# A change to a kernel

A Trainium2 kernel in raw Bass. Each change is traced through the code before it is run; then its result is given, and at the end why.

## The inputs

From the reference program:

~~~python
D_MODEL = 2048
BATCH = 1
SEQ = 256
DEPTH = 2
DEC_BATCH = 8
DEC_SEQ = 8
PAST_LEN = 2048
PAGE_SIZE = 128
M_HEADS = 8
M_DQK = D_MODEL // (2 * M_HEADS)
M_DV = D_MODEL // M_HEADS
M_CHUNK = 64
GATE_CAP = 15.0
H_DK = 128
H_HEADS = D_MODEL // H_DK
H_DV = D_MODEL // H_HEADS
H_FDIM = H_HEADS * H_DK
H_CHUNK = 32
FF_DIM = -(-8 * D_MODEL // (3 * 256)) * 256
N_MLSTM = (DEPTH + 1) // 2
N_HGRN = DEPTH // 2
M_IN = 2 * M_HEADS * M_DQK + 2 * M_HEADS * M_DV + 2 * M_HEADS
H_IN = 2 * H_FDIM + 2 * H_HEADS * H_DV
EPS = 1e-6
kernel_name = 'hybrid_mlstm_hgrn2_step'
_drawn_inputs = setup_inputs
def setup_inputs(seed: int = 0) -> dict:
    key = jax.random.key(seed)
    ks = jax.random.split(key, 24)
    nrm = jax.random.normal
    f32 = jnp.float32
    return {
        'x_prompt': nrm(ks[0], (BATCH, SEQ, D_MODEL), f32),
        'x_sample': nrm(ks[1], (DEC_BATCH, DEC_SEQ, D_MODEL), f32),
        'state_mlstm_C': 0.5 * nrm(ks[2], (N_MLSTM, DEC_BATCH, M_HEADS, M_DQK, M_DV), f32),
        'state_mlstm_n': jnp.abs(nrm(ks[3], (N_MLSTM, DEC_BATCH, M_HEADS, M_DQK), f32)),
        'state_mlstm_m': nrm(ks[4], (N_MLSTM, DEC_BATCH, M_HEADS), f32),
        'state_hgrn_S': 0.5 * nrm(ks[5], (N_HGRN, DEC_BATCH, H_HEADS, H_DK, H_DV), f32),
        'norm_mix_g': 1.0 + 0.02 * nrm(ks[6], (DEPTH, D_MODEL), f32),
        'norm_ffn_g': 1.0 + 0.02 * nrm(ks[7], (DEPTH, D_MODEL), f32),
        'norm_final_g': 1.0 + 0.02 * nrm(ks[8], (D_MODEL,), f32),
        'mlstm_w_in': nrm(ks[9], (N_MLSTM, D_MODEL, M_IN), f32) * D_MODEL ** -0.5,
        'mlstm_b_gates': jnp.concatenate([0.1 * nrm(ks[10], (N_MLSTM, M_HEADS), f32),
                                          3.0 + 3.0 * jax.random.uniform(ks[11], (N_MLSTM, M_HEADS), f32)], axis=-1),
        'mlstm_head_norm_g': 1.0 + 0.02 * nrm(ks[12], (N_MLSTM, M_HEADS * M_DV), f32),
        'mlstm_w_out': nrm(ks[13], (N_MLSTM, M_HEADS * M_DV, D_MODEL), f32) * (M_HEADS * M_DV) ** -0.5,
        'hgrn_w_in': nrm(ks[14], (N_HGRN, D_MODEL, H_IN), f32) * D_MODEL ** -0.5,
        'hgrn_lower_bounds': 0.1 * nrm(ks[15], (DEPTH, H_FDIM), f32),
        'hgrn_g_norm_g': 1.0 + 0.02 * nrm(ks[16], (N_HGRN, H_HEADS * H_DV), f32),
        'hgrn_w_out': nrm(ks[17], (N_HGRN, H_HEADS * H_DV, D_MODEL), f32) * (H_HEADS * H_DV) ** -0.5,
        'ffn_w_up': nrm(ks[18], (DEPTH, D_MODEL, 2 * FF_DIM), f32) * D_MODEL ** -0.5,
        'ffn_w_down': nrm(ks[19], (DEPTH, FF_DIM, D_MODEL), f32) * FF_DIM ** -0.5,
    }
def setup_inputs(seed=0):
    import zlib
    import numpy as np
    out = dict(_drawn_inputs(seed))
    spreads = {}
    factors = {'norm_final_g': 8.181,
     'mlstm_head_norm_g': 3.888,
     'hgrn_g_norm_g': 21.439,
     'norm_ffn_g': 2.93}
    for name, (base, spread) in spreads.items():
        noise = np.random.default_rng([zlib.crc32(name.encode()), seed]).standard_normal(out[name].shape)
        drawn = base * np.exp(spread * noise) if base else spread * noise
        out[name] = __import__('jax').numpy.asarray(drawn.astype(out[name].dtype))
    for name, factor in factors.items():
        out[name] = (out[name] * factor).astype(out[name].dtype)
    return out
~~~

## The kernel

This version passes the check below. Parts that the changes do not touch are left out, as marked.

~~~python
from contextlib import ExitStack
import concourse.bass as bass
from concourse import mybir
P = 128
D = 2048
KT = D // P
TP = 256
NB, TB = 8, 8
TS = NB * TB
T = TP + TS
ROW_GROUPS = 4
TW = T + TS
MH, MDV = 8, 256
# ... lines 14 to 20 left out
QK_SCALE = float(P) ** -0.5
# ... lines 22 to 27 left out
EXP_LN_SET = "natural_log_exp_and_others"
class Phase:
    def __init__(self, name, base, iters, per, k, ring, raw_before, weights, rows, columns, banks=2):
        self.name, self.base, self.iters, self.per, self.k = name, base, iters, per, k
# ... lines 32 to 34 left out
        self.end = base + iters * per
# ... lines 36 to 57 left out
def plan(w_m_in, w_m_out, w_h_in, w_h_out, w_up, w_down):
    phases, raw = [], [0, 0, 0, 0]
    def add(name, iters, per, k, weights, row0, columns, ring=4, banks=2):
# ... lines 61 to 73 left out
        for g, (first, n) in enumerate(GROUPS):
# ... lines 75 to 86 left out
def need(engine, semaphore, value):
    if not isinstance(value, int) or value > 0:
        engine.wait_ge(semaphore, value)
def trunk(nc, x_prompt, x_sample, C_in, n_in, m_in, S_in, norm_mix_g, norm_ffn_g, norm_final_g,
# ... lines 91 to 96 left out
    with ExitStack() as ctx:
        ctx.enter_context(nc.allow_non_contiguous_dma(reason="64 stabilisers and 16 biases, one word each"))
        def sb(name, shape, dt=F32):
            return ctx.enter_context(nc.sbuf_tensor(name, shape, dt))
        def sem(name):
            return ctx.enter_context(nc.semaphore(name))
        x = sb("x", [P, KT, T])
        h_hi = sb("h_hi", [P, KT, T], F32R)
        h_lo = sb("h_lo", [P, KT, T], F32R)
        g_hi = sb("g_hi", [P, KT, T], F32R)
        g_lo = sb("g_lo", [P, KT, T], F32R)
        raw = sb("raw", [P, 4, KT * P])
        w_hi = sb("w_hi", [P, 2, KT * P], F32R)
        w_lo = sb("w_lo", [P, 2, KT * P], F32R)
        ident = sb("ident", [P, P])
        ones = sb("ones", [P, P])
# ... lines 113 to 119 left out
        gains = sb("gains", [P, 7 * KT])
# ... lines 121 to 169 left out
        carve = Carve()
        x_tok = carve(3, D)
        vec_rows = carve(P, parts=7 * KT)
        bound_rows = carve(P, parts=2 * KT)
        n_rows = carve(P, parts=TS)
        wg_raw = carve(KT, 2 * MH)
        sumsq = carve(T)
        square = carve(2, T)
        bound_cols = carve(4, KT)
# ... lines 179 to 185 stand in the diff
        row_a, row_w = carve(TW), carve(TW)
        sum_restart, max_restart = carve(T), carve(T)
        rows8 = carve(NROWS, parts=MH)
        carve = Carve()
# ... lines 190 to 204 left out
        carve = Carve()
# ... lines 206 to 220 left out
        S = carve(NB, P)
# ... lines 222 to 228 left out
        carve = Carve()
        fa, f_sig, f_full = carve(2, T), carve(2, T), carve(2, T)
        fu = carve(T)
        carve = Carve()
        y_tok = carve(3, D)
        y_T = carve(2, T)
        y_end = carve.at
        assert y_end <= ARENA - (TP + P + TS)
        bank = [ctx.enter_context(nc.psum_tensor(f"bank{i}", [P, 512], F32)) for i in range(8)]
        MX = bank[2:8]
        I_TURNED, K_TURNED, OLD = bank[2][:, 0:3 * P], bank[3][:, 0:3 * P], bank[7][:, 2 * P:3 * P]
# ... lines 240 to 253 stand in the diff
        raw_landed = [sem(f"raw_landed{i}") for i in range(4)]
# ... lines 255 to 269 stand in the diff
        rows_turned, rows_kept, m_stored = sem("rows_turned"), sem("rows_kept"), sem("m_stored")
        x_done, x_hi_done, x_sq_done, x_lo_done = sem("x_done"), sem("x_hi_done"), sem("x_sq_done"), sem("x_lo_done")
        sumsq_ready, sum_done, rstd_ready = sem("sumsq_ready"), sem("sum_done"), sem("rstd_ready")
        m_row, m_turned, m_kept, m_expo, m_weights = sem("m_row"), sem("m_turned"), sem("m_kept"), sem("m_expo"), sem("m_weights")
        m_den, m_ratio, m_oturned = sem("m_den"), sem("m_ratio"), sem("m_oturned")
        m_wk, m_vturned, m_vkept, m_qw = sem("m_wk"), sem("m_vturned"), sem("m_vkept"), sem("m_qw")
        m_scores, m_att, m_num, m_hs = sem("m_scores"), sem("m_att"), sem("m_num"), sem("m_hs")
        m_sq, m_sig, m_rstd, m_gated = sem("m_sq"), sem("m_sig"), sem("m_rstd"), sem("m_gated")
        m_new0, m_new1, m_vhalf = sem("m_new0"), sem("m_new1"), sem("m_vhalf")
        m_Cp, m_C0, m_C1 = sem("m_Cp"), sem("m_C0"), sem("m_C1")
        C_landed, C_stored = sem("C_landed"), sem("C_stored")
        n_turned, n_done, n_stored = sem("n_turned"), sem("n_done"), sem("n_stored")
        g_gsig, g_scaled = sem("g_gsig"), sem("g_scaled")
        g_fsig, g_f, g_logf = sem("g_fsig"), sem("g_f"), sem("g_logf")
        g_sums, g_exps = sem("g_sums"), sem("g_exps")
        g_diff, g_pairexp = [sem(f"g_diff{i}") for i in range(3)], [sem(f"g_pairexp{i}") for i in range(3)]
        g_pair, g_keys, g_turned, g_levels = sem("g_pair"), sem("g_keys"), sem("g_turned"), sem("g_levels")
        g_ikept, g_kkept, g_ihalf, g_o, g_rstd, g_oturned = (sem("g_" + n) for n in ("ikept", "kkept", "ihalf", "o", "rstd", "oturned"))
        g_Sp = sem("g_Sp")
        g_S, g_full, g_hi_done, g_gated = sem("g_S"), sem("g_full"), sem("g_hi_done"), sem("g_gated")
        S_landed, S_stored = sem("S_landed"), sem("S_stored")
        f_a, f_sig_done, f_hidden = sem("f_a"), sem("f_sig_done"), sem("f_hidden")
        y_gained, y_turned, y_kept = sem("y_gained"), sem("y_turned"), sem("y_kept")
        y_scaled_dve, y_scaled_act, y_stored = sem("y_scaled_dve"), sem("y_scaled_act"), sem("y_stored")
        def apart(engine):
            engine.sem_inc(passed, 1)
        def load_first(sp, ph, s):
            sp.wait_ge(lo_done, 2 * (ph.base + s - 2))
            shape = 2 if ph.small(s) else ph.blocks(s)
            sp.dma_start(raw[:, ph.slot(s), 0:ph.blocks(s) * P].rearrange("p (k m) -> p k m", k=shape),
                         ph.source(s)).then_inc(raw_landed[ph.slot(s)], 16)
        def load_tile(sp, ph, it, s):
            n = ph.base + it * ph.per + s
            base, step = ph.columns[s]
            column = base + it * step if isinstance(it, int) else sp.snap(base + it * step)
            freed = n - 3 + 1
            need(sp, lo_done, 2 * freed if isinstance(it, int) else sp.snap(2 * freed))
            if not isinstance(it, int):
                apart(sp)
            sp.dma_start(raw[:, s % ph.ring, 0:ph.k * P].rearrange("p (k m) -> p k m", k=ph.k),
                         ph.rows[:, :, bass.ds(column, P)]).then_inc(raw_landed[s % ph.ring], 16)
        def half_of(ph, s, half):
            return slice(half * ph.blocks(s) * P // 2, (half + 1) * ph.blocks(s) * P // 2)
        def split_high(act, ph, it, s):
            n = ph.base + it * ph.per + s
            act.wait_ge(raw_landed[ph.slot(s)], ph.landed(it, s) * 16)
            need(act, gemm_done, n - 1)
# ... lines 317 to 325 stand in the diff
                                  w_hi[:, s % 2, part].bitcast(F32), ALU.subtract).then_inc(lo_done, 1)
        def product_steps(pe, ph, s, ks, hi, lo, before_k=None, b=None):
            out = bank[s % ph.banks if b is None else b][:, 0:T]
            for k in ks:
                if before_k:
                    before_k(k)
                tile_hi = w_hi[:, s % 2, k * P:(k + 1) * P]
                tile_lo = w_lo[:, s % 2, k * P:(k + 1) * P]
                pe.matmul(out, tile_hi, hi[:, k, :], start=(k == 0), stop=False)
                pe.matmul(out, tile_hi, lo[:, k, :], start=False, stop=False)
                last = pe.matmul(out, tile_lo, hi[:, k, :], start=False, stop=(k == ph.blocks(s) - 1))
            return last
        def small_tile(pe, ph, s, outs):
            pe.wait_ge(lo_done, 2 * (ph.base + s + 1))
# ... lines 340 to 346 left out
            last.then_inc(gemm_done, 1)
        def products(pe, ph, it, s, hi, lo, before_k=None, b=None):
            n = ph.base + it * ph.per + s
            for half in range(2):
                pe.wait_ge(lo_done, 2 * n + half + 1)
                ks = range(half * ph.blocks(s) // 2, (half + 1) * ph.blocks(s) // 2)
                last = product_steps(pe, ph, s, ks, hi, lo, before_k, b)
            last.then_inc(gemm_done, 1)
        NORM_GAIN = (GAIN_MIX[0], GAIN_FFN[0], GAIN_MIX[1], GAIN_FFN[1], None)
        def x_tile_act(act, r, j, parity):
            act.wait_ge(x_done, r * KT + j + 1)
            apart(act)
            if NORM_GAIN[r] is not None:
                act.activation(h_hi[:, bass.ds(j, 1), :], x[:, bass.ds(j, 1), :], ACT.Copy,
                               scale=gains[:, bass.ds(NORM_GAIN[r] + j, 1)]).then_inc(x_hi_done, 1)
            need(act, sumsq_ready, r * KT + j - 1)
            apart(act)
            act.activation(square[:, parity, :], x[:, bass.ds(j, 1), :], ACT.Square).then_inc(x_sq_done, 1)
        def x_tile_dve(dve, r, j, parity, first):
            if NORM_GAIN[r] is not None:
                dve.wait_ge(x_hi_done, r * KT + j + 1)
                dve.scalar_tensor_tensor(h_lo[:, bass.ds(j, 1), :], x[:, bass.ds(j, 1), :],
                                         gains[:, bass.ds(NORM_GAIN[r] + j, 1)],
                                         h_hi[:, bass.ds(j, 1), :].bitcast(F32),
                                         ALU.mult, ALU.subtract).then_inc(x_lo_done, 1)
            dve.wait_ge(x_sq_done, r * KT + j + 1)
            if first:
                dve.tensor_scalar(sumsq, square[:, parity, :], 1.0, None, ALU.mult).then_inc(sumsq_ready, 1)
            else:
                dve.tensor_tensor(sumsq, sumsq, square[:, parity, :], ALU.add).then_inc(sumsq_ready, 1)
            dve.drain()
            if r == 4:
                need(dve, y_turned, j - 1)
                apart(dve)
                dve.tensor_scalar(y_T[:, parity:parity + 1, :], x[:, bass.ds(j, 1), :],
                                  gains[:, bass.ds(GAIN_FINAL + j, 1)], None, ALU.mult).then_inc(y_gained, 1)
        def norm_pe(pe, r):
# ... lines 384 to 390 stand in the diff
            act.drain()
            act.activation(rstd[:, :], rstd[:, :], ACT.Exp, scale=-0.5).then_inc(rstd_ready, 1)
        M_IN, M_OUT, H_IN, H_OUT = by_name["m_in"], by_name["m_out"], by_name["h_in"], by_name["h_out"]
        M_FIRST, H_FIRST = by_name["m_out_first"], by_name["h_out_first"]
# ... lines 395 to 397 left out
        def near_width(li):
            return 3 * 32 if li == len(LEVELS) or 2 * LEVELS[li] <= TB else 2 * 32
        x_sources = ((x_prompt[0, 0:P, :], P), (x_prompt[0, P:TP, :], P), (x_sample.rearrange("a b d -> (a b) d"), TS))
# ... lines 401 to 407 stand in the diff
            for ph in phases:
                if ph is M_FIRST or ph is H_FIRST:
                    for s in range(ph.per):
                        if ph is M_FIRST and ph.slot(s) == 3:
# ... lines 412 to 418 stand in the diff
                        for s in range(ph.per):
                            load_tile(sp, ph, it, s)
            for part in range(2):
                c = slice(part * D // 2, (part + 1) * D // 2)
                for b, (dst, n) in enumerate(((y_prompt[0, 0:P, :], P), (y_prompt[0, P:TP, :], P),
                                              (y_sample.rearrange("a b d -> (a b) d"), TS))):
                    if b == 1:
                        sp.wait_ge(y_scaled_act, part + 1)
                    else:
                        sp.wait_ge(y_scaled_dve, 2 * part + (1 if b == 0 else 2))
                    sp.dma_start(dst[:, c], y_tok[0:n, b, c]).then_inc(y_stored, 16)
            sp.wait_ge(y_stored, 96)
        @block.gpsimd
        def _(pool):
# ... lines 433 to 436 left out
            pool.affine_select(out=ident[:, :], in_=ones[:, :], pattern=[[-1, P]], compare_op=ALU.is_equal,
                               fill=0.0, base=0, channel_multiplier=1).then_inc(ones_ready, 1)
# ... lines 439 to 498 left out
            for j in range(1, ROW_GROUPS):
                pool.tensor_tensor(tree[:, :, 0:32], tree[:, :, 0:32], tree[:, :, 32 * j:32 * j + 32], ALU.add)
                pool.drain()
            for b in range(3):
                pool.tensor_copy(tree_mask[:, :, 32 * b:32 * b + 32], tree[:, :, 0:32])
            pool.drain()
# ... lines 505 to 511 stand in the diff
            pool.dma_start(m_out[0].rearrange("b h -> h b"), row_m[0:MH, TP + TB - 1:T:TB]).then_inc(m_stored, 16)
            pool.wait_ge(m_stored, 32)
            def store_C(h):
                pool.wait_ge(m_C1, h + 1)
                apart(pool)
                at = h
                pool.dma_start(C_dst[bass.ds(at, 1)], C).then_inc(C_stored, 16)
                pool.dma_start(C_prompt[0, 0, bass.ds(at, 1)], C_p).then_inc(C_stored, 16)
# ... lines 520 to 526 left out
            pool.dma_start(n_out[0].rearrange("b h c -> (b h) c"), n_stage[0:TS, :]).then_inc(n_stored, 16)
            pool.dma_start(n_prompt[0, 0], n_stage[TS:TS + MH, :]).then_inc(n_stored, 16)
            pool.wait_ge(n_stored, 32)
            pool.wait_ge(evac_done, H_IN.base + 1)
            pool.dma_start(S, S_src[0]).then_inc(S_landed, 16)
            def store_S(h):
                pool.wait_ge(g_S, h + 1)
                apart(pool)
                at = h
                pool.dma_start(S_dst[bass.ds(at, 1)], S).then_inc(S_stored, 16)
                pool.dma_start(S_prompt[0, 0, bass.ds(at, 1)], S_p).then_inc(S_stored, 16)
# ... lines 538 to 544 left out
        def _(act):
            for row, v in ((0, norm_mix_g.rearrange("l (k p) -> (l k) p", p=P)),
                           (2 * KT, norm_ffn_g.rearrange("l (k p) -> (l k) p", p=P)),
# ... lines 548 to 582 stand in the diff
                for p0 in (0, 32):
                    act.activation(t_gate[p0:p0 + MH], z_gate[p0:p0 + MH], ACT.Tanh, scale=1.0 / CAP,
                                   bias=gate_bias[p0:p0 + MH, 1:2])
                act.drain()
                act.preload_act_table_set(EXP_LN_SET)
                act.activation(t_gate[32:32 + MH], t_gate[32:32 + MH], ACT.Exp, scale=-CAP)
                act.drain()
                act.activation(t_gate[32:32 + MH], t_gate[32:32 + MH], ACT.Ln, bias=ones[32:32 + MH, 0:1]).then_inc(gates_capped, 1)
# ... lines 591 to 599 left out
                act.activation(rows_main[0:MH], rows8[:, 0:R_EM], ACT.Copy).then_inc(rows_hi, 1)
# ... lines 601 to 614 left out
            def m6(h):
# ... lines 616 to 622 left out
                act.activation(m_rs, m_rs, ACT.Exp, scale=-0.5).then_inc(m_rstd, 1)
                act.wait_ge(evac_done, M_IN.base + 6 * h + 6)
# ... lines 625 to 627 left out
            def m_body(it, before):
                for s in range(6):
                    split_high(act, M_IN, it, s)
# ... lines 631 to 633 left out
                        m7(before)
                    if s == 3:
                        m2(it)
# ... lines 637 to 643 stand in the diff
            split_high(act, M_IN, 0, 5)
            m4(0)
            with act.Fori(1, MH) as it:
                m_body(it, it - 1)
            def keep_y(j, parity):
# ... lines 649 to 651 left out
                at = j * P if isinstance(j, int) else act.snap(j * P)
                act.activation(y_tok[:, 0:2, bass.ds(at, P)], tile[:, 0:TP].rearrange("p (b c) -> p b c", b=2), ACT.Copy)
                act.activation(y_tok[0:TS, 2:3, bass.ds(at, P)],
                               tile[0:TS, TP:TP + P].rearrange("p (b c) -> p b c", b=1), ACT.Copy).then_inc(y_kept, 1)
            def x_phase(ph, r):
                first = ph.first_tile
# ... lines 658 to 719 left out
            def pair_exps(h, i):
                act.wait_ge(g_diff[i], h + 1)
                for u in range(2):
                    l = LEVELS[2 * i + u]
                    first, second = halves(pairs[2 * i + u], l)
# ... lines 725 to 809 left out
            act.wait_ge(sum_done, 5)
# ... lines 811 to 813 left out
            for p0, cols in ((P, slice(0, 2)), (TS, slice(2, 3))):
                last = act.activation(rstd_cols[0:p0, cols], rstd_cols[0:p0, cols], ACT.Exp, scale=-0.5)
            last.then_inc(rstd_ready, 1)
            keep_y(KT - 1, (KT - 1) % 2)
            act.drain()
            for part in range(2):
                c = slice(part * D // 2, (part + 1) * D // 2)
# ... lines 821 to 854 stand in the diff
                dve.drain()
                for v, fill in ((sum_restart, 0.0), (max_restart, -FAR)):
                    dve.memset(v[0:MH, 0:1], fill)
                    dve.memset(v[0:MH, TP:T:TB], fill)
# ... lines 859 to 864 stand in the diff
                dve.wait_ge(rstd_ready, 1)
                for p0 in (0, 32):
                    last = dve.tensor_tensor(z_gate[p0:p0 + MH], MX[0][p0:p0 + MH, 0:T], rstd[p0:p0 + MH, :], ALU.mult)
                last.then_inc(gates_scaled, 1)
                dve.drain()
                dve.tensor_tensor(bounds[:, 0, :], bound_cols[:, 2, :], bound_cols[:, 3, :], ALU.max)
                dve.drain()
# ... lines 872 to 881 stand in the diff
                dve.drain()
                dve.tensor_tensor_scan(row_b[0:MH], sum_restart[0:MH], row_w[0:MH, 0:T], 0.0, ALU.mult, ALU.add)
                dve.drain()
                dve.tensor_tensor(row_a[0:MH, 0:T], row_a[0:MH, 0:T], row_b[0:MH], ALU.subtract)
# ... lines 886 to 923 left out
            def keep_gate_columns():
# ... lines 925 to 928 left out
                dve.tensor_tensor(rows_main[32:32 + MH], rows8[:, 0:R_EM], rows_main[0:MH].bitcast(F32),
                                  ALU.subtract).then_inc(rows_ready, 1)
# ... lines 931 to 935 left out
            def evac_scaled(out, b, scale=None, cols=slice(0, T)):
                src = bank[b][:, cols]
                if scale is None:
                    return dve.tensor_tensor(out, src, rstd[:, cols], ALU.mult)
                return dve.scalar_tensor_tensor(out, src, scale, rstd[:, cols], ALU.mult, ALU.mult)
# ... lines 941 to 951 stand in the diff
                return v[:, bass.ds(h, 1)]
            def m1(h):
                need(dve, m_turned, h)
                dve.tensor_scalar(head_rows, ones[:, :], head_of_row[:, bass.ds(h, 1)], None, ALU.mult).then_inc(m_row, 1)
            def m2(h):
                dve.wait_ge(m_turned, h + 1)
                for out, src, blk in ((slice(0, TP), slice(0, TP), 0), (slice(TP, TP + P), slice(P, TP), 1)):
                    dve.scalar_tensor_tensor(att[:, out], MX[0][:, src], gate_cols[:, 0, blk, bass.ds(h, 1)],
                                             penal[:, out], ALU.subtract, ALU.max)
                dve.scalar_tensor_tensor(in_quarters(att[:, TP + P:]), packed(MX[0][:, TP:T]), gate_cols[:, 0, 2, bass.ds(h, 1)],
                                         packed(penal[:, TP + P:]), ALU.subtract, ALU.max).then_inc(m_expo, 1)
# ... lines 963 to 1040 left out
            def m_body(it, before):
                for s in range(6):
# ... lines 1043 to 1049 left out
                        m8(before)
                    if s == 3:
                        m3(it)
                    if s:
# ... lines 1054 to 1068 stand in the diff
            m3(0)
            split_low(dve, M_IN, 0, 5)
            m_evac(0, 4)
            m4(0)
# ... lines 1073 to 1075 left out
            def x_evac(ph, r, it, s):
                n = it * 4 + s
                j = ph.first_tile + n
                dve.wait_ge(gemm_done, ph.base + n + 1)
                add = dve.tensor_tensor(x[:, bass.ds(j, 1), :], x[:, bass.ds(j, 1), :],
                                        bank[s % ph.banks][:, 0:T].rearrange("p (a t) -> p a t", a=1), ALU.add)
                add.then_inc(evac_done, 1)
                if r is not None:
                    dve.wait_ge(evac_done, ph.base + n + 1)
                    dve.sem_inc(x_done, 1)
                    x_tile_dve(dve, r, j, s % 2, isinstance(j, int) and j == 0)
            def first_add(ph, s, outs):
                dve.wait_ge(gemm_done, ph.base + s + 1)
# ... lines 1089 to 1113 left out
            def x_phase(ph, r, boundary):
                for s in range(4):
# ... lines 1116 to 1118 left out
                    if s == 0 and ph.first_tile:
                        first = M_FIRST if ph is M_OUT else H_FIRST
# ... lines 1121 to 1188 left out
            def h_evac(h, s):
# ... lines 1190 to 1192 left out
                else:
                    out, scale = ((hf, None), (hq, QK_SCALE), None, (hg, None))[s]
# ... lines 1195 to 1198 left out
            def pair_diffs(h, i):
                for u in range(2):
                    l = LEVELS[2 * i + u]
                    w = level_width(l)
                    A = hA[:, 0:w].rearrange("p (n r) -> p n r", r=2 * l)
# ... lines 1204 to 1206 left out
            def pair_factors(h, i):
                dve.wait_ge(g_pairexp[i], h + 1)
                for u in range(2):
                    l = LEVELS[2 * i + u]
                    w = level_width(l)
                    first, second = halves(pairs[2 * i + u], l)
# ... lines 1213 to 1219 left out
            def spread_near():
                dve.drain()
                shape = (P, 2, ROW_GROUPS, 32)
# ... lines 1223 to 1236 left out
            def h4(h):
# ... lines 1238 to 1240 left out
                for cols, w in ((slice(0, TP), SEG), (slice(TP, T), TB)):
                    A, end = segment_ends(hA[:, cols], w)
# ... lines 1243 to 1286 left out
            def sample_S(h):
                for g in range(ROW_GROUPS):
                    for u in range(2):
                        b = sequence(g, u)
                        end = TP + b * TB + TB - 1
# ... lines 1292 to 1376 left out
            dve.wait_ge(rstd_ready, 5)
            for part in range(2):
                c = slice(part * D // 2, (part + 1) * D // 2)
                if part == 1:
                    dve.wait_ge(y_kept, KT)
                for b, n in ((0, P), (2, TS)):
                    dve.tensor_scalar(y_tok[0:n, b, c], y_tok[0:n, b, c], rstd_cols[0:n, b:b + 1], None,
# ... lines 1384 to 1437 stand in the diff
                    for b in range(3):
                        src = row[0:MH, b * P:(b + 1) * P]
                        last = pe.transpose(MX[1][:, which * 3 * MH + b * MH:which * 3 * MH + (b + 1) * MH],
                                            src, ident[0:MH, 0:MH])
                last.then_inc(rows_turned, 1)
            def turn(mx, src, inc=None):
                for b in range(3):
                    part = src[:, b * P:(b + 1) * P]
                    last = pe.transpose(MX[mx][:, b * P:(b + 1) * P], part, ident[:, :])
                return last
            def m1(h):
                pe.wait_ge(m_row, h + 1)
                need(pe, m_C0, h)
                pe.wait_ge(rows_ready, 1)
                pe.matmul(MX[0][:, 0:R_EM], head_rows, rows_main, start=True, stop=True)
                pe.wait_ge(evac_done, M_IN.base + 6 * h + 1)
                turn(2, kT).then_inc(m_turned, 1)
            def m3(h):
                pe.wait_ge(m_kept, h + 1)
                need(pe, m_C1, h)
                pe.wait_ge(evac_done, M_IN.base + 6 * h + 3)
# ... lines 1459 to 1483 left out
            def m5(h):
# ... lines 1485 to 1490 left out
                pe.matmul(MX[5][:, 0:MDV + 1], att[:, TP + P:], v_tok[:, 2, :], start=False, stop=True,
                          skip_group_check=True).then_inc(m_num, 1)
# ... lines 1493 to 1509 left out
            def m_body(it, before):
                for s in range(6):
                    products(pe, M_IN, it, s, h_hi, h_lo)
                    if s == 0:
                        m6(before)
                    if s == 4:
# ... lines 1516 to 1527 stand in the diff
            m5(0)
            with pe.Fori(1, MH) as it:
                m_body(it, it - 1)
            def turn_y(j, parity):
                pe.wait_ge(y_gained, j + 1)
                need(pe, y_kept, j - 1)
                for b, n in enumerate((P, P, TS)):
# ... lines 1535 to 1545 left out
            def ffn(layer, r_in):
                for g, (first, n) in enumerate(GROUPS):
                    up, down = by_name[f"up{layer}{g}"], by_name[f"down{layer}{g}"]
                    def x_ready(k):
                        pe.wait_ge(x_lo_done, r_in * KT + k + 1)
# ... lines 1551 to 1651 left out
            def last_heads(tile, k):
                at = (tile, k)
# ... lines 1654 to 1691 left out
    for i, shape in enumerate(_OUTS):
# ... lines 1693 to 1696 left out
~~~

## The check

Each version is built for the chip and then run in the instruction-level simulator with its race detector on. The run must end, and the outputs must be finite and agree with the reference within bounds. A version can fail by a data race, a semaphore race, a deadlock, NaN or inf, wrong values, a read of memory that it has not written, or a refusal by the build. The simulator fills memory that was never written with NaN and refuses most reads of bytes that still belong to an earlier tile.

## Change 1, to the kernel above

~~~diff
--- before.py
+++ after.py
@@ -179,7 +179,9 @@
         sq_cols, sq_sums = carve(6), carve(3)
         sq_diag = square.rearrange("p a t -> p (a t)")[:, 0:TP + TS]
         tree = carve(len(LEVELS), P)
+        row_pick, wg = carve(40), carve(KT, 2 * MH)
         assert carve.at <= ARENA - (TP + P + TS)
+        gate_parts = sumsq
         carve = Carve()
         carve.at = 2 * TW + 2 * TW + 2 * T
         z_gate, t_gate, row_b = carve(T), carve(T), carve(T)
@@ -240,14 +242,10 @@
         FAR_LEVEL, ACROSS = bank[4][:, 0:P], bank[5][:, 2 * P:3 * P]
         LEVEL = [bank[4][:, c:c + w] for c, w in ((128, 64), (192, 64), (256, 64), (320, 96), (416, 96))]
         LEVEL += [bank[5][:, c:c + 96] for c in (0, 96)]
-        TURNED = bank[4:7]
-        SQUARES_AT = (9, 10, 11, 12, 13, 14)
-        ZEROS_AT = {**{j: 3 for j in range(9)}, 9: 9}
-        GATES_AT = {11: (0, 3), 12: (3, 6), 13: (6, 9), 14: (9, 11), 15: (11, 13), 16: (13, 15), 17: (15, 16)}
-        TILE_0_AT = {14: (0, 1), 15: (1, 5), 16: (5, 10), 17: (10, 16)}
-        squares_out = [v[:, half * D // 2:(half + 1) * D // 2] for v in (raw[:, 3, :], g_hi[:, 7:14, :].rearrange("p a t -> p (a t)"),
-                                                                        g_lo[:, 7:14, :].rearrange("p a t -> p (a t)")) for half in range(2)]
-        gw_hi, gw_lo = (v[:, 0:7, :].rearrange("p a t -> p (a t)")[:, 0:KT * P] for v in (g_hi, g_lo))
+        TURNED = bank[3:8]
+        squares_out = [v[:, 7:14, :].rearrange("p a t -> p (a t)")[:, half * D // 2:(half + 1) * D // 2]
+                       for v in (g_hi, g_lo) for half in range(2)]
+        zeros = g_hi[:, 2, :]
         NUMERATORS = (MX[2], MX[3], MX[5])
         M_TURNED = (MX[1], MX[4])
         NEW_C, NEW_S = (0, 2, 3, 5), (0, 1, 2, 3)
@@ -255,15 +253,15 @@
         passed = sem("passed")
         hi_done, lo_done = sem("hi_done"), sem("lo_done")
         gemm_done, evac_done = sem("gemm_done"), sem("evac_done")
-        X_PARTS = ((0, 4), (4, 10), (10, KT))
+        X_PARTS = ((0, 2), (2, 6), (6, 11), (11, KT))
         x_landed = [sem(f"x_landed{i}") for i in range(len(X_PARTS))]
-        gains_landed, vectors_landed, wg_landed = sem("gains_landed"), sem("vectors_landed"), sem("wg_landed")
+        mix_landed, gains_landed, vectors_landed, wg_landed = (sem(n + "_landed") for n in ("mix", "gains", "vectors", "wg"))
         ones_ready, consts_ready, masks_ready = sem("ones_ready"), sem("consts_ready"), sem("masks_ready")
         x_turned, cols_turned, cols_kept = sem("x_turned"), sem("cols_turned"), sem("cols_kept")
-        zeros_done = sem("zeros_done")
-        wg_zero, wg_hi_ready, wg_lo_ready = sem("wg_zero"), sem("wg_hi_ready"), sem("wg_lo_ready")
+        zeros_ready, wg_ready = sem("zeros_ready"), sem("wg_ready")
+        x_kept_dve, x_kept_act = sem("x_kept_dve"), sem("x_kept_act")
         lb_diff, lb_exp = sem("lb_diff"), sem("lb_exp")
-        gates_done = sem("gates_done")
+        gate_parts_done, gate_parts_kept, gates_done = sem("gate_parts_done"), sem("gate_parts_kept"), sem("gates_done")
         rows_hi, rows_ready = sem("rows_hi"), sem("rows_ready")
         gates_scaled, gates_capped, gates_summed, gates_exp = sem("gates_scaled"), sem("gates_capped"), sem("gates_summed"), sem("gates_exp")
         sq_cols_ready, sq_diag_ready = sem("sq_cols_ready"), sem("sq_diag_ready")
@@ -317,9 +315,9 @@
             for half in range(2):
                 part = half_of(ph, s, half)
                 act.activation(w_hi[:, s % 2, part], raw[:, ph.slot(s), part], ACT.Copy).then_inc(hi_done, 1)
-        def split_low(dve, ph, it, s):
+        def split_low(dve, ph, it, s, parts=(0, 1)):
             n = ph.base + it * ph.per + s
-            for half in range(2):
+            for half in parts:
                 part = half_of(ph, s, half)
                 dve.wait_ge(hi_done, 2 * n + half + 1)
                 dve.tensor_tensor(w_lo[:, s % 2, part], raw[:, ph.slot(s), part],
@@ -384,7 +382,8 @@
             pe.wait_ge(sumsq_ready, (r + 1) * KT)
             pe.matmul(MX[5][:, 0:T], ones[:, :], sumsq, start=True, stop=True).then_inc(sum_done, 1)
         def norm_act(act, r, evacuated):
-            act.preload_act_table_set(EXP_LN_SET)
+            if r:
+                act.preload_act_table_set(EXP_LN_SET)
             need(act, evac_done, evacuated)
             act.wait_ge(sum_done, r + 1)
             act.activation(rstd[:, :], MX[5][:, 0:T], ACT.Ln, scale=1.0 / D, bias=eps_col[:, :])
@@ -401,7 +400,8 @@
         block = ctx.enter_context(nc.Block())
         @block.sync
         def _(sp):
-            for q, (j0, j1) in enumerate(X_PARTS[:2]):
+            load_tile(sp, M_IN, 0, 0)
+            for q, (j0, j1) in enumerate(X_PARTS):
                 for b, (src, n) in enumerate(x_sources):
                     sp.dma_start(x_tok[0:n, b, j0 * P:j1 * P], src[:, j0 * P:j1 * P]).then_inc(x_landed[q], 16)
             sp.dma_start(wg_raw, mlstm_w_in[0].rearrange("(k p) m -> p k m", p=P)[:, :, 3 * D:3 * D + 2 * MH]).then_inc(wg_landed, 16)
@@ -412,7 +412,7 @@
                             sp.wait_ge(C_stored, MH * 32)
                         load_first(sp, ph, s)
                     continue
-                for s in range(ph.per):
+                for s in range(1 if ph is M_IN else 0, ph.per):
                     load_tile(sp, ph, 0, s)
                 if ph.iters > 1:
                     with sp.Fori(1, ph.iters) as it:
@@ -505,7 +505,7 @@
             sample = tree_mask[:, :, 2 * 32:]
             pool.affine_select(out=sample, in_=sample, pattern=[[0, len(LEVELS)], [0, 32]], compare_op=ALU.is_ge,
                                fill=0.0, base=TS - 1, channel_multiplier=-1).then_inc(masks_ready, 1)
-            pool.wait_ge(sq_cols_ready, 1)
+            pool.wait_ge(sq_diag_ready, 1)
             pool.dma_start(C, C_src[0]).then_inc(C_landed, 16)
             pool.wait_ge(gates_summed, 1)
             pool.dma_start(m_prompt[0].rearrange("a h -> h a"), row_m[0:MH, TP - 1:TP]).then_inc(m_stored, 16)
@@ -548,35 +548,25 @@
                            (4 * KT, norm_final_g.rearrange("(k p) -> k p", p=P)),
                            (5 * KT, mlstm_head_norm_g.rearrange("l (k p) -> (l k) p", p=P)),
                            (6 * KT, hgrn_g_norm_g.rearrange("l (k p) -> (l k) p", p=P))):
-                act.dma_start(vec_rows[row:row + v.shape[0], :], v).then_inc(gains_landed, 16)
-            j0, j1 = X_PARTS[2]
-            for b, (src, n) in enumerate(x_sources):
-                act.dma_start(x_tok[0:n, b, j0 * P:j1 * P], src[:, j0 * P:j1 * P]).then_inc(x_landed[2], 16)
+                act.dma_start(vec_rows[row:row + v.shape[0], :], v).then_inc(gains_landed if row else mix_landed, 16)
             act.preload_act_table_set(EXP_LN_SET)
+            split_high(act, M_IN, 0, 0)
             act.wait_ge(cols_kept, 1)
             for j in range(KT):
                 act.wait_ge(x_turned, j + 1)
-                act.activation(h_hi[:, j, :], TURNED[j % 3][:, 0:T], ACT.Copy, scale=gains[:, j:j + 1]).then_inc(x_hi_done, 1)
-                if j == 9:
-                    act.wait_ge(wg_landed, 16)
-                    act.wait_ge(wg_zero, 2)
-                    act.wait_ge(zeros_done, 1)
-                    wide = gw_hi.rearrange("p (k m) -> p k m", k=KT)
-                    act.activation(wide[:, :, 0:MH], wg_raw[:, :, 0:MH], ACT.Copy)
-                    act.activation(wide[:, :, 32:32 + MH], wg_raw[:, :, MH:], ACT.Copy).then_inc(wg_hi_ready, 1)
-                if j in SQUARES_AT:
-                    b, half = divmod(SQUARES_AT.index(j), 2)
-                    n = (P, P, TS)[b]
-                    for q in range(len(X_PARTS)):
-                        act.wait_ge(x_landed[q], 48)
-                    last = act.activation(squares_out[SQUARES_AT.index(j)][0:n], x_tok[0:n, b, half * D // 2:(half + 1) * D // 2],
-                                          ACT.Square, accum_out=sq_cols[0:n, 2 * b + half:2 * b + half + 1])
-                    if j == SQUARES_AT[-1]:
-                        last.then_inc(sq_cols_ready, 1)
-                if j == 11:
-                    split_high(act, M_IN, 0, 0)
+                act.activation(h_hi[:, j, :], TURNED[j % 5][:, 0:T], ACT.Copy, scale=gains[:, j:j + 1]).then_inc(x_hi_done, 1)
+                if j % 2:
+                    act.activation(x[:, j, :], TURNED[j % 5][:, 0:T], ACT.Copy).then_inc(x_kept_act, 1)
             act.sem_inc(x_sq_done, KT)
             split_high(act, M_IN, 0, 1)
+            for q in range(len(X_PARTS)):
+                act.wait_ge(x_landed[q], 48)
+            for at, out in enumerate(squares_out):
+                b, half = divmod(at, 2)
+                last = act.activation(out, x_tok[:, b, half * D // 2:(half + 1) * D // 2], ACT.Square,
+                                      accum_out=sq_cols[:, at:at + 1])
+            last.then_inc(sq_cols_ready, 1)
+            split_high(act, M_IN, 0, 2)
             act.wait_ge(consts_ready, 1)
             def gate_rows():
                 act.wait_ge(gates_scaled, 1)
@@ -637,7 +627,6 @@
                     if s == 5:
                         m4(it)
             norm_act(act, 0, 0)
-            split_high(act, M_IN, 0, 2)
             gate_rows()
             split_high(act, M_IN, 0, 4)
             m2(0)
@@ -821,34 +810,50 @@
                 act.activation(y_tok[:, 1, c], y_tok[:, 1, c], ACT.Copy, scale=rstd_cols[:, 1:2]).then_inc(y_scaled_act, 1)
         @block.vector
         def _(dve):
-            dve.memset(gw_hi.bitcast(F32), 0.0).then_inc(wg_zero, 1)
-            dve.memset(gw_lo.bitcast(F32), 0.0).then_inc(wg_zero, 1)
+            dve.memset(zeros.bitcast(F32), 0.0).then_inc(zeros_ready, 1)
             dve.memset(sq_cols, 0.0)
+            dve.memset(row_pick, 0.0)
+            dve.wait_ge(ones_ready, 1)
+            dve.drain()
+            for out, first in ((row_pick[:, 0:MH], 0), (row_pick[:, 32:32 + MH], MH)):
+                dve.tensor_tensor(out, ident[:, first:first + MH], ident[:, 32 + first:32 + first + MH], ALU.add)
+            for g in (2, 3):
+                dve.drain()
+                for out, first in ((row_pick[:, 0:MH], 32 * g), (row_pick[:, 32:32 + MH], 32 * g + MH)):
+                    dve.tensor_tensor(out, out, ident[:, first:first + MH], ALU.add)
             dve.wait_ge(cols_turned, 1)
-            dve.tensor_copy(gains[:, :], bank[2][:, 0:7 * KT]).then_inc(cols_kept, 1)
+            dve.tensor_copy(gains[:, 0:2 * KT], bank[2][:, 0:2 * KT]).then_inc(cols_kept, 1)
             dve.drain()
+            split_low(dve, M_IN, 0, 0)
             for j in range(KT):
                 dve.wait_ge(x_hi_done, j + 1)
-                dve.scalar_tensor_tensor(h_lo[:, j, :], TURNED[j % 3][:, 0:T], gains[:, j:j + 1], h_hi[:, j, :].bitcast(F32),
+                need(dve, x_kept_act, (j + 1) // 2)
+                dve.scalar_tensor_tensor(h_lo[:, j, :], TURNED[j % 5][:, 0:T], gains[:, j:j + 1], h_hi[:, j, :].bitcast(F32),
                                          ALU.mult, ALU.subtract).then_inc(x_lo_done, 1)
-                dve.tensor_copy(x[:, j, :], TURNED[j % 3][:, 0:T]).then_inc(x_done, 1)
-                if j == 9:
-                    dve.wait_ge(wg_hi_ready, 1)
-                    lo_wide = gw_lo.rearrange("p (k m) -> p k m", k=KT)
-                    hi_wide = gw_hi.rearrange("p (k m) -> p k m", k=KT).bitcast(F32)
-                    dve.tensor_tensor(lo_wide[:, :, 0:MH], wg_raw[:, :, 0:MH], hi_wide[:, :, 0:MH], ALU.subtract)
-                    dve.tensor_tensor(lo_wide[:, :, 32:32 + MH], wg_raw[:, :, MH:], hi_wide[:, :, 32:32 + MH],
-                                      ALU.subtract).then_inc(wg_lo_ready, 1)
-                if j == 12:
-                    split_low(dve, M_IN, 0, 0)
+                if j % 2 == 0:
+                    dve.tensor_copy(x[:, j, :], TURNED[j % 5][:, 0:T]).then_inc(x_kept_dve, 1)
+                if j == 13:
+                    dve.wait_ge(wg_landed, 16)
+                    dve.tensor_tensor(wg, wg_raw,
+                                      gains[:, 0:KT].rearrange("p (k a) -> p k a", a=1).to_broadcast((P, KT, 2 * MH)),
+                                      ALU.mult).then_inc(wg_ready, 1)
+            dve.sem_inc(x_done, KT)
             dve.sem_inc(sumsq_ready, KT)
             split_low(dve, M_IN, 0, 1)
+            for q in range(len(X_PARTS)):
+                dve.wait_ge(x_landed[q], 48)
+            dve.scalar_tensor_tensor(raw[0:TS, 3, :], x_tok[0:TS, 2, :], 1.0, x_tok[0:TS, 2, :], ALU.mult, ALU.mult,
+                                     accum_out=sq_cols[0:TS, 4:5])
+            dve.wait_ge(gate_parts_done, 1)
+            dve.tensor_copy(gate_parts, MX[0][:, 0:T]).then_inc(gate_parts_kept, 1)
             dve.wait_ge(sq_cols_ready, 1)
+            dve.drain()
             dve.tensor_tensor(sq_sums, sq_cols[:, 0:6:2], sq_cols[:, 1:6:2], ALU.add)
             dve.drain()
             for b, n in enumerate((P, P, TS)):
                 last = dve.tensor_scalar(sq_diag[:, b * P:b * P + n], ident[:, 0:n], sq_sums[:, b:b + 1], None, ALU.mult)
             last.then_inc(sq_diag_ready, 1)
+            split_low(dve, M_IN, 0, 2)
             def gate_rows():
                 dve.memset(sum_restart[0:MH], 1.0)
                 dve.memset(max_restart[0:MH], 0.0)
@@ -859,6 +864,7 @@
                 dve.wait_ge(cols_turned, 2)
                 dve.tensor_copy(bound_cols[:, 2:4, :], bank[3][:, 0:2 * KT].rearrange("p (l k) -> p l k", l=2))
                 dve.tensor_copy(n_cols[:, :, :], bank[3][:, 2 * KT:2 * KT + TS].rearrange("p (b h) -> p b h", b=NB))
+                dve.tensor_copy(gains[:, 2 * KT:], bank[3][:, P + 2 * KT:P + 7 * KT])
                 dve.wait_ge(vectors_landed, 80)
                 for p0 in (0, 32):
                     dve.tensor_scalar(gate_bias[p0:p0 + MH, 1:2], gate_bias[p0:p0 + MH, 0:1], 1.0 / CAP, None, ALU.mult)
@@ -872,10 +878,12 @@
                 for l in range(2):
                     last = dve.tensor_tensor(bound_cols[:, l, :], bound_cols[:, 2 + l, :], bounds[:, 0, :], ALU.subtract)
                 last.then_inc(lb_diff, 1)
-                split_low(dve, M_IN, 0, 2)
+                m_evac(0, 0)
+                m_evac(0, 1)
                 dve.memset(rows_main.bitcast(F32), 0.0)
                 dve.memset(rows8[:, R_EM + TP:], 1.0)
                 dve.tensor_tensor(head_of_row[:, :], ident[:, 0:MH], ident[:, 32:32 + MH], ALU.add)
+                split_low(dve, M_IN, 0, 3, (0,))
                 dve.wait_ge(gates_capped, 1)
                 dve.tensor_scalar(row_w[0:MH, 0:T], t_gate[32:32 + MH], -1.0, None, ALU.mult)
                 dve.tensor_scalar(row_a[0:MH, 0:T], t_gate[0:MH], CAP, None, ALU.mult)
@@ -941,11 +949,11 @@
             def evac_twice(out, b, scale=None):
                 evac_scaled(out[:, 0:T], b, scale)
                 return evac_scaled(out[:, T:TW], b, scale, slice(TP, T))
-            def m_evac(h, s):
+            def m_evac(h, s, b=None):
                 dve.wait_ge(gemm_done, M_IN.base + 6 * h + s + 1)
                 if s < 3:
                     out, scale = ((kT, QK_SCALE), (vT[:, 0, :], None), (vT[:, 1, :], None))[s]
-                    evac_twice(out, s % 2, scale).then_inc(evac_done, 1)
+                    evac_twice(out, s % 2 if b is None else b, scale).then_inc(evac_done, 1)
                 else:
                     evac_scaled((qT, oT[:, 0, :], oT[:, 1, :])[s - 3], s % 2).then_inc(evac_done, 1)
             def head_col(v, h):
@@ -1054,15 +1062,12 @@
                         m_evac(it, s - 1)
                     if s in (1, 2, 4, 5):
                         {1: m1, 2: m2, 4: m4, 5: m5}[s](it)
-            dve.wait_ge(rstd_ready, 1)
-            m_evac(0, 0)
             gate_rows()
-            m_evac(0, 1)
-            split_low(dve, M_IN, 0, 3)
-            m_evac(0, 2)
+            split_low(dve, M_IN, 0, 3, (1,))
+            m_evac(0, 2, 6)
+            split_low(dve, M_IN, 0, 4)
             keep_gate_columns()
             m1(0)
-            split_low(dve, M_IN, 0, 4)
             lower_bounds()
             m_evac(0, 3)
             m2(0)
@@ -1384,54 +1389,60 @@
                                       ALU.mult).then_inc(y_scaled_dve, 1)
         @block.tensor
         def _(pe):
-            def multiply_zeros(n):
-                for i in range(n):
-                    last = pe.matmul(MX[5][:, 0:T], gw_hi[:, 0:P], gw_hi[:, 0:T], start=True, stop=True)
+            pe.wait_ge(zeros_ready, 1)
+            for i in range(24):
+                pe.matmul(MX[0][:, 0:T], zeros[:, 0:P], zeros, start=True, stop=True)
+            pe.wait_ge(ones_ready, 1)
+            pe.wait_ge(mix_landed, 16)
+            pe.transpose(bank[2][:, 0:2 * KT], vec_rows[0:2 * KT], ident[0:2 * KT, 0:2 * KT]).then_inc(cols_turned, 1)
+            def first_tile_step(k):
+                if k % (KT // 2) == 0:
+                    pe.wait_ge(lo_done, 2 * k // KT + 1)
+                pe.wait_ge(x_lo_done, k + 1)
+                return product_steps(pe, M_IN, 0, (k,), h_hi, h_lo)
+            for j in range(KT):
+                for q, (j0, j1) in enumerate(X_PARTS):
+                    if j == j0:
+                        pe.wait_ge(x_landed[q], 48)
+                if j >= 5:
+                    pe.wait_ge(x_lo_done, j - 4)
+                    if j % 2:
+                        pe.wait_ge(x_kept_dve, (j - 5) // 2 + 1)
+                    else:
+                        pe.wait_ge(x_kept_act, (j - 4) // 2)
+                for b, n in enumerate((P, P, TS)):
+                    last = pe.transpose(TURNED[j % 5][:, b * P:b * P + n], x_tok[0:n, b, j * P:(j + 1) * P], ident[0:n, 0:n])
+                last.then_inc(x_turned, 1)
+                if j >= 2:
+                    first_tile_step(j - 2)
+            first_tile_step(KT - 2)
+            first_tile_step(KT - 1).then_inc(gemm_done, 1)
+            def gate_products(first, end):
+                pe.wait_ge(wg_ready, 1)
+                pe.wait_ge(cols_kept, 1)
+                pe.wait_ge(x_kept_dve, (end + 1) // 2)
+                pe.wait_ge(x_kept_act, end // 2)
+                for k in range(first, end):
+                    last = pe.matmul(MX[0][32 * (k % 4):32 * (k % 4) + 2 * MH, 0:T], wg[:, k, :], x[:, k, :], start=(k < 4), stop=(k >= KT - 4),
+                                     skip_group_check=True)
                 return last
-            pe.wait_ge(wg_zero, 1)
-            multiply_zeros(12)
-            pe.wait_ge(ones_ready, 1)
-            for j in range(KT + 2):
-                if j < KT:
-                    for q, (j0, j1) in enumerate(X_PARTS):
-                        if j == j0:
-                            pe.wait_ge(x_landed[q], 48)
-                    need(pe, x_done, j - 2)
+            def beside_second_tile(k):
+                if k == 4:
+                    gate_products(12, KT).then_inc(gate_parts_done, 1)
+                if k == 9:
+                    pe.wait_ge(gate_parts_kept, 1)
+                    pe.matmul(MX[0][0:40, 0:T], row_pick, gate_parts, start=True, stop=True).then_inc(gates_done, 1)
+                if k == 11:
+                    pe.wait_ge(sq_diag_ready, 1)
                     for b, n in enumerate((P, P, TS)):
-                        last = pe.transpose(TURNED[j % 3][:, b * P:b * P + n], x_tok[0:n, b, j * P:(j + 1) * P], ident[0:n, 0:n])
-                    last.then_inc(x_turned, 1)
-                if j == 0:
-                    pe.wait_ge(gains_landed, 80)
-                    pe.transpose(bank[2][:, 0:7 * KT], vec_rows, ident[0:7 * KT, 0:7 * KT]).then_inc(cols_turned, 1)
-                if j in ZEROS_AT:
-                    last = multiply_zeros(ZEROS_AT[j])
-                    if j == max(ZEROS_AT):
-                        last.then_inc(zeros_done, 1)
-                for k in range(*GATES_AT.get(j, (0, 0))):
-                    if k == 0:
-                        pe.wait_ge(wg_lo_ready, 1)
-                        pe.wait_ge(cols_kept, 1)
-                    pe.wait_ge(x_lo_done, k + 1)
-                    hi, lo = gw_hi[:, k * P:(k + 1) * P], gw_lo[:, k * P:(k + 1) * P]
-                    pe.matmul(MX[0][:, 0:T], hi, h_hi[:, k, :], start=(k == 0), stop=False)
-                    pe.matmul(MX[0][:, 0:T], hi, h_lo[:, k, :], start=False, stop=False)
-                    last = pe.matmul(MX[0][:, 0:T], lo, h_hi[:, k, :], start=False, stop=(k == KT - 1))
-                    if k == KT - 1:
-                        last.then_inc(gates_done, 1)
-                if j in TILE_0_AT:
-                    k0_, k1_ = TILE_0_AT[j]
-                    for k in range(k0_, k1_):
-                        if k % (KT // 2) == 0:
-                            pe.wait_ge(lo_done, 2 * k // KT + 1)
-                        last = product_steps(pe, M_IN, 0, (k,), h_hi, h_lo)
-            last.then_inc(gemm_done, 1)
-            pe.wait_ge(sq_diag_ready, 1)
-            for b, n in enumerate((P, P, TS)):
-                last = pe.matmul(MX[5][:, b * P:b * P + n], ones[:, :], sq_diag[:, b * P:b * P + n], start=True, stop=True)
-            last.then_inc(sum_done, 1)
-            pe.wait_ge(vectors_landed, 80)
-            pe.transpose(bank[3][:, 0:2 * KT], bound_rows, ident[0:2 * KT, 0:2 * KT])
-            pe.transpose(bank[3][:, 2 * KT:2 * KT + TS], n_rows, ident[0:TS, 0:TS]).then_inc(cols_turned, 1)
+                        last = pe.matmul(MX[5][:, b * P:b * P + n], ones[:, :], sq_diag[:, b * P:b * P + n], start=True, stop=True)
+                    last.then_inc(sum_done, 1)
+                    pe.wait_ge(vectors_landed, 80)
+                    pe.wait_ge(gains_landed, 64)
+                    pe.transpose(bank[3][:, 0:2 * KT], bound_rows, ident[0:2 * KT, 0:2 * KT])
+                    pe.transpose(bank[3][:, 2 * KT:2 * KT + TS], n_rows, ident[0:TS, 0:TS])
+                    pe.transpose(bank[3][:, P:P + 7 * KT], vec_rows, ident[0:7 * KT, 0:7 * KT]).then_inc(cols_turned, 1)
+            gate_products(0, 12)
             def rows_to_columns():
                 pe.wait_ge(gates_exp, 1)
                 for which, row in ((0, row_a), (1, row_w), (2, rows8[:, R_EM:])):
@@ -1516,12 +1527,11 @@
                         m3(it)
                     if s in (1, 4, 5):
                         {1: m1, 4: m4, 5: m5}[s](it)
-            products(pe, M_IN, 0, 1, h_hi, h_lo)
-            pe.wait_ge(evac_done, 1)
-            products(pe, M_IN, 0, 2, h_hi, h_lo)
-            products(pe, M_IN, 0, 3, h_hi, h_lo, lambda k: rows_to_columns() if k == 2 else None)
-            m1(0)
-            products(pe, M_IN, 0, 4, h_hi, h_lo)
+            products(pe, M_IN, 0, 1, h_hi, h_lo, beside_second_tile)
+            products(pe, M_IN, 0, 2, h_hi, h_lo, None, 6)
+            pe.wait_ge(evac_done, 2)
+            products(pe, M_IN, 0, 3, h_hi, h_lo, lambda k: rows_to_columns() if k == 12 else None)
+            products(pe, M_IN, 0, 4, h_hi, h_lo, lambda k: m1(0) if k == 4 else None)
             m3(0)
             m4(0)
             products(pe, M_IN, 0, 5, h_hi, h_lo)
~~~

### Trace

**Step 1. The diff, in order.**
- Arena: adds `row_pick` (40 words) and `wg` (KT×16 = 256 words); `gate_parts = sumsq`.
- `TURNED` goes from banks 4-6 to banks 3-7. `squares_out` becomes four halves in `g_hi`/`g_lo` rows 7-13; `zeros = g_hi[:, 2, :]`.
- `X_PARTS` has four parts; `mix_landed`, `zeros_ready`, `wg_ready`, `x_kept_dve`, `x_kept_act`, `gate_parts_done`, `gate_parts_kept` are new.
- `split_low` takes `parts`. `norm_act` skips its preload for r = 0.
- SP loads tile 0 first, then all of x. Pool's C load waits on `sq_diag_ready`.
- ACT: splits tile 0 early, copies odd x tiles, squares at the end, splits tile 2 before the norm.
- DVE: builds `row_pick`, `wg`, copies even x tiles, squares the sample rows into `raw[0:TS, 3, :]`; `m_evac(0,0)`, `m_evac(0,1)` and half of split 3 move into `gate_rows`; `m_evac(0,2,6)`; split 4 moves earlier.
- PE: new first loop, gate products in four partition groups, tile 2 in bank 6, `m1(0)` inside tile 4.

**Step 2. Start-up.** PE waits `zeros_ready`, runs 24 zero matmuls into MX[0] (bank 2, all 128 partitions, 320 columns), then waits `ones_ready` and `mix_landed` 16. The norm_mix_g DMA has row 0 and 2·16 = 32 rows, exactly `vec_rows[0:2 * KT]`. The other four DMAs give `gains_landed` 64, awaited before the full transpose. ACT's `split_high(0)` needs only raw slot 0, whose load is SP's first. DVE then passes `cols_turned` 1, and `cols_kept` frees ACT. No cycle.

**Step 3. Five-bank ring.** At j = 0-4 PE writes banks 3-7 fresh. At j = 5 it reuses bank 3: `x_lo_done >= 1` and `x_kept_dve >= 1` cover tile 0. At j = 6, tile 1: `x_lo_done >= 2`, `x_kept_act >= 1`. At j = 15, tile 10: `x_lo_done >= 11`, `x_kept_dve >= 6` (tiles 0,2,...,10). ACT's high read precedes `x_lo_done`, since DVE waits `x_hi_done`. Can ACT and DVE meet in one bank? For odd j DVE waits `x_kept_act >= (j+1)//2`, after ACT's second read; for even j ACT reads only once, before `x_hi_done`. Both parities are serialised.

**Step 4. Tile 0.** Step k waits `x_lo_done >= k+1`, and `lo_done` 1 at k = 0, 2 at k = 8. DVE gives both before its loop, from `hi_done` 1 and 2. Step k runs after the transposes of tile k+2, so it awaits only tiles already turned. The last step raises `gemm_done` to 1.

**Step 5. Gate products.** `gate_products(0, 12)` stands before `products(…, 1, …)`. It waits `wg_ready` (DVE, j = 13), `x_kept_dve >= 6`, `x_kept_act >= 6`: even and odd tiles below 12. At k = 4 of tile 1 the rest waits 8 and 8. Outputs begin at partitions 0, 32, 64, 96, 16 wide. `start` for k < 4 occurs once per quadrant, and the Trainium skill on PSUM states that first_mm clears bits per bank × quadrant, so no group clears another's. It also allows column tiles at 0/32/64/96. Operands are both F32, so that pairing is consistent.

Does DVE's copy of all 128 partitions meet unwritten memory at rows 16-31? The zero matmuls wrote all rows; the gain transpose left finite values in columns 0:32. `row_pick` is zero on those rows: its ones are at 32g+i and 32g+8+i only. Output rows 0-7 and 32-39 get the four-group sums, and rows 8-31 zero. The gate reads at p0 = 0 and 32 match.

**Step 6. `row_pick` and `wg` order.** memset, drain, two adds, drain, two, drain, two; a drain follows the gains copy. PE reads `row_pick` after `gate_parts_kept`. `wg` reads gains columns 0:16, copied and drained. The late write `gains[:, 2 * KT:]` takes bank 3 columns P+32 to P+112, filled by the third transpose before `cols_turned` 2. 80 columns each side.

**Step 7. Squares.** ACT writes `sq_cols` 0-3; DVE writes column 4 for 64 rows; column 5 stays zero from the memset, as do rows 64-127 of column 4. The sums 0+1, 2+3, 4+5 are the three blocks. A drain precedes the add. `squares_out` needs 2048 of 7·320 = 2240 words and misses `zeros`. `raw[:, 3]`: `freed = n - 3 + 1` matches three slots in the first phase, and Pool's C load now waits for `sq_diag_ready`, behind DVE's drains. If C lies in slot 3, the order holds.

**Step 8. Tile 1's side work.** k = 4 raises `gate_parts_done`; DVE reaches its wait after `split_low(1)` and its square, neither needing later PE work. At k = 9 PE waits for the copy; at k = 11 for `sq_diag_ready`, needing ACT's squares, which wait only on x. Banks 7 and 3 last held x tiles 14 and 15; `x_lo_done` 16, `x_kept_dve` 8 and `x_kept_act` 8 have been awaited. The removed `gates_done` path is not needed: `rstd_ready` follows `sum_done`, issued after the gate matmul, and matmuls complete in program order.

**Step 9. Accumulator banks.** Tile 2 in bank 6 (last x tile 13, released). Tile 3 uses bank 1 after `evac_done` 2, tile 4 bank 0. `m_evac(0,2,6)` reads bank 6; `m3` waits `evac_done` 3 before going on. Tile 5 in bank 1 needs evacuation of tile 3: `split_low(5)` stands after `m_evac(0, 3)` on DVE, and tile 5 awaits it.

**Step 10. Overlays.** `sum_restart`, `z_gate` and kT lie over x_tok; DVE writes them after `sq_cols_ready` and its own drained square, and PE's turns are finished. `vec_rows` lies past x_tok's 6144 words, and the memsets of `rows_main` and `rows8` follow `cols_turned` 2. The arena assert grows 296 words; ARENA is not printed.

**Step 11. Could moved splits hang?** DVE's `split_low(3, (0,))` precedes `gates_summed`. ACT's `split_high(3)` is in left-out lines, after `gates_capped`. If before its wait for `gates_summed`, all proceeds; if after, a cycle forms. Those lines cannot be judged. Likewise `split_low(4)` now precedes `keep_gate_columns`, and ACT's `split_high(4)` follows its `gate_rows`; no printed ACT line there waits on `rows_kept`. PE tile 3's k = 12 waits `gates_exp`, which needs no later PE result. `m1(0)` in tile 4 needs `m_row`, `rows_ready`, `evac_done` 1, all reached on DVE after `split_low(4)`.

**Step 12. Table set.** ACT runs only Copy and Square between its preload and the r = 0 Ln, so skipping that preload leaves the set loaded.

**Step 13. Weighing.** No printed line yields a fault. The riskiest new access is DVE's full-height copy of MX[0], closed by the zero matmuls and `row_pick`. The residual risks are the unseen place of `split_high(3)`, the arena total and the builder's view of a group at partition 96. The forecast is a pass.

Verdict before the run: it passes the check (chance of passing: 77 in 100).

### Result

The version passed the check. It also gave the right result on a Trainium2 chip.

## Why change 1 passed

A near version failed with a data race:

~~~text
PsumBankConflict: PSUM bank conflict (core 0): DVE READ(bank4) and the earlier Activation READ(bank4) both use PSUM bank 4, partitions 0-31, and nothing orders them: the earlier instruction is Activation instruction #10 and engine DVE is only synchronized with Activation instructions through #9.
Prior Instruction I-1228 : ACT Activation out=[dt.float32@x_set+320:[[5120, 128], [1, 320]]] in=[dt.float32@bank4_set:[[512, 128], [1, 320]], 0, 1, 0] func=ActivationFunctionType.Copy  update:S[x_kept_act]++1
[cut]
~~~

From that version to this one:

~~~diff
--- before.py
+++ after.py
@@ -828,4 +828,5 @@
             for j in range(KT):
                 dve.wait_ge(x_hi_done, j + 1)
+                need(dve, x_kept_act, (j + 1) // 2)
                 dve.scalar_tensor_tensor(h_lo[:, j, :], TURNED[j % 5][:, 0:T], gains[:, j:j + 1], h_hi[:, j, :].bitcast(F32),
                                          ALU.mult, ALU.subtract).then_inc(x_lo_done, 1)
@@ -837,5 +838,4 @@
                                       gains[:, 0:KT].rearrange("p (k a) -> p k a", a=1).to_broadcast((P, KT, 2 * MH)),
                                       ALU.mult).then_inc(wg_ready, 1)
-            dve.wait_ge(x_kept_act, KT // 2)
             dve.sem_inc(x_done, KT)
             dve.sem_inc(sumsq_ready, KT)
@@ -848,4 +848,5 @@
             dve.tensor_copy(gate_parts, MX[0][:, 0:T]).then_inc(gate_parts_kept, 1)
             dve.wait_ge(sq_cols_ready, 1)
+            dve.drain()
             dve.tensor_tensor(sq_sums, sq_cols[:, 0:6:2], sq_cols[:, 1:6:2], ALU.add)
             dve.drain()
~~~

For odd `j`, ACT reads bank `TURNED[j % 5]` twice: once for `h_hi`, which raises `x_hi_done`, and once for `x[:, j, :]`, which raises `x_kept_act`. DVE then reads the same bank for `h_lo`. Waiting only for `x_hi_done` would leave ACT's second read unordered with DVE's.

`need(dve, x_kept_act, (j + 1) // 2)` closes this. At `j = 1` it waits for 1, and at `j = 15` for 8. At even `j` it asks for `j // 2`, the earlier odd tiles; there ACT reads the bank only once.

The near version lacks that line. Its message names the pair: I-1228 writes `x_set+320`, which is `x[:, 1, :]` since T is 320, from `bank4`, which is `TURNED[1]`; the other access is DVE's read of bank 4. DVE was synchronized only through Activation instruction #9, and the copy is #10. The wait `x_kept_act, KT // 2` after the loop came after every such read. The new wait reaches the same 8 at `j = 15`, so the later one could go. The repair also adds `dve.drain()` before the `sq_sums` add; the message does not concern that line, and it does not order ACT's read against DVE's.

The deciding rule is in the Trainium skill's PSUM page: two engines in one bank and quadrant at the same time collide, read against read included. The message applies the same rule. The passing version also ran correctly on the chip; no chip run of the near version is shown.

The trace in hindsight. The forecast was right. Step 3 decided it: it asked whether ACT and DVE meet in one bank and quoted the wait that orders them.

Step 8 is false in "The removed `gates_done` path": the semaphore is still declared, and `.then_inc(gates_done, 1)` follows the `row_pick` matmul. Step 11 is false in "all reached on DVE after `split_low(4)`": `evac_done` 1 comes from `m_evac(0, 0)` inside `gate_rows`, before that split.

Step 7 rested on an unprinted ring size, step 10 on the unprinted place of kT and ARENA, and step 11 on the unseen `split_high` of tile 3. The pass settles the arena total, the possible cycle and the build's view of the group at partition 96.

To carry over. When an engine gains a second read of a PSUM bank after the increment that releases the bank to another engine, check that the other engine waits for the second read too, or that the second read waits for the other engine's read, even if both only read.
